# A change to a kernel

A Trainium2 kernel in raw Bass. Each change is traced through the code before it is run; then its result is given, and at the end why.

## The inputs

From the reference program:

~~~python
D_MODEL = 1024
BATCH = 1
SEQ = 512
DEPTH = 1
N_HEADS = 8
N_KV_HEADS = 2
HEAD_DIM = 64
Q_PER_KV = N_HEADS // N_KV_HEADS
ROT_DIM = HEAD_DIM // 4
ROPE_THETA = 500000.0
CMP_LEN = 32
CMP_STRIDE = 16
CMP_HIDDEN = 256
SLC_LEN = 64
SLC_TOPK = 16
WINDOW = 512
Q_BLOCK = 128
ATTN_WIDTH = N_HEADS * HEAD_DIM
KV_WIDTH = N_KV_HEADS * HEAD_DIM
SSM_WIDTH = 512
SSM_GROUP = 16
SSM_GROUPS = SSM_WIDTH // SSM_GROUP
SSM_STATE = 64
SSM_CHUNK = 128
D_FF = 2816
CONV_WIDTH = 3
EPS = 1e-6
NEG_INF = -1e30
FORCE_SCORE = 1e4
IN_SIZES = (ATTN_WIDTH, KV_WIDTH, KV_WIDTH, KV_WIDTH, KV_WIDTH, KV_WIDTH, KV_WIDTH,
            3 * N_HEADS, SSM_WIDTH, D_MODEL, D_MODEL)
IN_OFFSETS = tuple(int(v) for v in np.cumsum(IN_SIZES)[:-1])
D_IN = int(sum(IN_SIZES))
kernel_name = "hybrid_nsa_s5_convffn_block"
~~~

The reference program's inputs, by name, type and shape:

~~~text
x: float32 [1, 512, 1024]
positions: int32 [1, 512]
norm_mix: float32 [1, 1024]
w_in: float32 [1, 1024, 3864]
cmp_k_pe: float32 [1, 32, 64]
cmp_k_w1: float32 [1, 2048, 256]
cmp_k_w2: float32 [1, 256, 64]
cmp_v_pe: float32 [1, 32, 64]
cmp_v_w1: float32 [1, 2048, 256]
cmp_v_w2: float32 [1, 256, 64]
ssm_a_re: float32 [1, 32, 64]
ssm_a_im: float32 [1, 32, 64]
ssm_b_re: float32 [1, 32, 64, 16]
ssm_b_im: float32 [1, 32, 64, 16]
ssm_c_re: float32 [1, 32, 16, 64]
ssm_c_im: float32 [1, 32, 16, 64]
ssm_d: float32 [1, 512]
ssm_log_dt: float32 [1, 32]
ssm_w_glu: float32 [1, 512, 512]
w_proj_a: float32 [1, 512, 1024]
w_proj_b: float32 [1, 512, 1024]
w_out: float32 [1, 1024, 1024]
norm_ffn: float32 [1, 1024]
w_up: float32 [1, 1024, 5632]
conv_w: float32 [1, 3, 5632]
conv_b: float32 [1, 5632]
w_down: float32 [1, 2816, 1024]
norm_final: float32 [1024]
~~~

## The kernel

This version passes the check below. Parts that the changes do not touch are left out, as marked.

~~~python
from contextlib import ExitStack
import math
import numpy as np
import concourse.bass as bass
from concourse import mybir
from concourse.alu_op_type import AluOpType as ALU
ACT = mybir.ActivationFunctionType
F32 = mybir.dt.float32
F32R = mybir.dt.float32r
BF16 = mybir.dt.bfloat16
I32 = mybir.dt.int32
AX = mybir.AxisListType.X
P = 128
T = 512
D = 1024
KT = D // P
NQT = T // P
HD = 64
NKV = 2
REP = 4
NCMP = 31
NCP = 32
# ... lines 23 to 34 left out
RING = 4
# ... lines 36 to 42 left out
U_V = 0
# ... lines 44 to 48 left out
U_Q = (14, 16, 18, 21)
# ... lines 50 to 56 left out
VN = 256 + 24
CST = {}
# ... lines 59 to 61 left out
    at = 0
# ... lines 63 to 66 left out
N_CST = _columns(CST, [("ident", P), ("perm", P), ("causal", P), ("cadd", NQT * 64), ("c01", NQT * 64),
# ... lines 68 to 73 left out
    def __init__(self, eng, sem, start=0):
        self.eng, self.sem, self.n, self.reg, self.per, self.at = eng, sem, start, None, 0, 0
# ... lines 76 to 86 left out
        self.reg, self.per, self.at = reg, per, self.n
# ... lines 88 to 91 left out
def build(nc, wst, xT, cst_d, pre_d, late_d, pos_d, outT):
    with ExitStack() as ctx:
        def at(name, shape, dt, offset):
            return nc.alloc_sbuf_tensor_at(name, shape, dt, offset=offset)
        def sem(name):
            return ctx.enter_context(nc.semaphore(name))
        K = 1024
# ... lines 99 to 102 left out
        wh = at("wh", [P, RING, KT, P], F32R, B0 + 48 * K)
        wl = at("wl", [P, RING, KT, P], F32R, B0 + 64 * K)
        wf = at("wf", [P, RING, KT, P], F32, B0 + 80 * K)
        late = at("late", [P, N_LATE], F32, B0 + 96 * K)
        cst = at("cst", [P, N_CST], F32, B0 + 97 * K)
        ones = at("ones", [P, P], F32, B0 + 101 * K)
        R0 = B0 + 102 * K
        q32 = at("q32", [P, REP, T], F32, R0)
        ksh = at("ksh", [P, 2, NKV, T], F32R, R0 + 8 * K)
        ksl = at("ksl", [P, 2, NKV, T], F32R, R0 + 16 * K)
        vst = at("vst", [P, NQT, 2 * NKV, P], F32R, R0 + 24 * K)
        kch = at("kch", [P, NKV, NCP], F32R, R0 + 32 * K)
        kcl = at("kcl", [P, NKV, NCP], F32R, R0 + 32 * K + 256)
        vcs = at("vcs", [2 * NCP, NKV, P], F32R, R0 + 32 * K + 512)
        gt = at("gt", [P, NQT, 24], F32, R0 + 33 * K + 512)
        identb = at("identb", [P, P], BF16, R0 + 34 * K)
        maskb = at("maskb", [P, P], BF16, R0 + 34 * K + 256)
        R1 = R0 + 34 * K + 512
        pre = at("pre", [P, N_PRE], F32, R1)
        cosT = at("cosT", [P, T], F32, R1 + 6 * K)
        sinT = at("sinT", [P, T], F32, R1 + 8 * K)
        xr = at("xr", [P, 2, T], F32, R1 + 10 * K)
        rt = at("rt", [P, 2, T], F32, R1 + 14 * K)
# ... lines 126 to 135 stand in the diff
        bb = at("bb", [P, 2, 2, NP, GH], F32, R1 + 42 * K - 256)
        ltab = at("ltab", [P, 2, HP, TC + 1, GH], F32, R1 + 46 * K - 256)
        ttab = at("ttab", [P, 2, HP, P], F32, R1 + 55 * K - 256)
        vre = at("vre", [P, 2, HP, NC], F32, R1 + 63 * K - 256)
        uin = at("uin", [P, 2 * HP, NC], F32, R1 + 67 * K + 256)
        rtab = at("rtab", [P, 2, HP, NC], F32, R1 + 18 * K)
        w2t = at("w2t", [P, 2, HP, P], F32, B0)
        ksb = at("ksb", [GH, 2 * HP, P], F32, B0)
        mtab = at("mtab", [P, 2 * HP, P], F32, B0 + 8 * K)
        atmp = at("atmp", [P, HP * (TC + 1) * GH], F32, R1 + 63 * K - 256)
        xs = at("xs", [P, 2, 2, HP, NC], F32, R1 + 55 * K - 256)
        ysb = at("ysb", [P, 2 * HP, NC], F32, R1 + 26 * K)
        uperm = at("uperm", [P, 2, TC, NC], F32, R1 + 10 * K)
        posi = at("posi", [P, T], I32, R1 + 22 * K)
# ... lines 150 to 152 left out
        def psum(i, *dims):
            v = bank[i][:]
            if not dims:
                return v
            n = int(np.prod(dims))
            names = "abcd"[:len(dims)]
            return v[:, 0:n].rearrange(f"p ({' '.join(names)}) -> p {' '.join(names)}",
                                       **dict(zip(names, dims)))
        def c(name, rows=slice(None)):
            return cst[rows, CST[name][0]:CST[name][1]]
        def pr(name, rows=slice(None)):
            return pre[rows, PRE[name][0]:PRE[name][1]]
        def lt(name):
            return late[:, LATE[name][0]:LATE[name][1]]
        x_in = [sem(f"x_in{i}") for i in range(4)]
        pre_in, cst_in, late_in, pos_in = sem("pre_in"), sem("cst_in"), sem("late_in"), sem("pos_in")
        x_back = sem("x_back")
        w_in = [sem(f"w_in{i}") for i in range(RING)]
        w_hi, w_lo, w_used = sem("w_hi"), sem("w_lo"), sem("w_used")
        sq_ok, ss_ok = sem("sq_ok"), sem("ss_ok")
        var_ok, sd_ok = sem("var_ok"), sem("sd_ok")
        ones_ok, zero_ok = sem("ones_ok"), sem("zero_ok")
        h_ok, hh_ok, hl_ok = sem("h_ok"), sem("hh_ok"), sem("hl_ok")
        dve, act = sem("dve"), sem("act")
        ang_ok, trig_ok = sem("ang_ok"), sem("trig_ok")
        bf_ok = sem("bf_ok")
# ... lines 179 to 184 stand in the diff
        perm_ok, roped = sem("perm_ok"), sem("roped")
        kh_ok = sem("kh_ok")
        u_put = [sem(f"u_put{i}") for i in range(4)]
        u_get = sem("u_get")
        sk_ok = sem("sk_ok")
        w2_ok, tr_ok, t_ok = sem("w2_ok"), sem("tr_ok"), sem("t_ok")
        l_ok, kk_ok, kse_ok = sem("l_ok"), sem("kk_ok"), sem("kse_ok")
        m_in = sem("m_in")
        vm_ok, ve_ok, xs_ok = sem("vm_ok"), sem("ve_ok"), sem("xs_ok")
        ym_ok, ye_ok, y_put, y_in = sem("ym_ok"), sem("ye_ok"), sem("y_put"), sem("y_in")
        FEAT = [U_KC, U_VC] + [U_U + i for i in range(4)]
        FEAT += [U_KSL, U_KWN] + list(U_Q)
        place = {u: n for n, u in enumerate(FEAT)}
        rope_place = {u: n for n, u in enumerate([U_KSL, U_KWN] + list(U_Q))}
# ... lines 199 to 204 left out
        yah = at("yah", [P, REP, T], F32R, R1)
        yal = at("yal", [P, REP, T], F32R, R1 + 8 * K)
        qs = at("qs", [P, NKV, T], F32R, R1 + 16 * K)
        prob = at("prob", [P, 1280], F32, R1 + 20 * K)
        pc = at("pc", [P, NQT, NKV, NCP], F32, R1 + 31 * K)
        small = at("small", [P, 40], F32, R1 + 32 * K)
        olo = at("olo", [P, T], F32, R1 + 33 * K)
        y32 = at("y32", [P, T], F32, R1 + 35 * K)
        graw = at("graw", [P, 2 * KT, T], F32, R1 + 39 * K)
# ... lines 214 to 231 left out
        yraw = at("yraw", [P, 4, TC, NC], F32, R0)
        yg = at("yg", [P, 4, T], F32, R0 + 8 * K)
        ygh = at("ygh", [P, 4, T], F32R, R0 + 16 * K)
        ygl = at("ygl", [P, 4, T], F32R, R0 + 24 * K)
        ybh = at("ybh", [P, 4, T], F32R, R0)
        ybl = at("ybl", [P, 4, T], F32R, R1 + 16 * K)
        yb = at("yb", [P, 2, T], F32, R1 + 25 * K)
# ... lines 239 to 241 left out
        sgl = at("sgl", [P, 2, T], F32, R1 + 29 * K)
        mt = at("mt", [P, 2, 2, T], F32, R0 + 16 * K)
        mgh = at("mgh", [P, KT, T], F32R, R1 + 39 * K)
        mgl = at("mgl", [P, KT, T], F32R, R1 + 55 * K)
        sg_ok, mg_ok = sem("sg_ok"), sem("mg_ok")
        ml_ok = sem("ml_ok")
        T0 = R0 + 88 * K
        gth = at("gth", [P, UPC, T], F32R, R0)
        gtl = at("gtl", [P, UPC, T], F32R, R0 + 44 * K)
# ... lines 251 to 253 left out
        sq2 = at("sq2", [P, T], F32, R0 + 8 * K)
        acc = at("acc", [P, T], F32, R0 + 12 * K)
        acc3 = at("acc3", [P, T], F32, T0 + 4 * K)
        nt = at("nt", [P, 3, T], F32, R0 + 24 * K)
# ... lines 258 to 270 left out
        def tensor_attention_to_end(pe, ready, three):
            M = nc.tensor
# ... lines 273 to 275 left out
            pe.wait_ge(gelu_ok, 4)
# ... lines 277 to 279 left out
            with pe.Fori(0, REP, 1) as r:
                def gates_part(j, part):
# ... lines 282 to 285 left out
                    for k in range(4 * part, 4 * part + 4):
                        ins = three(psum(0), wh[:, s, k], wl[:, s, k], hh[:, k], hl[:, k], k == 0, k == KT - 1)
                    if part:
                        ins.then_inc(w_used, 1)
                def scores(i):
                    kv, b = i // 2, i % 2
                    if i == 0:
                        pe.wait_ge(q_hi, r * 2 + 2)
                        pe.wait_ge(q_lo, r * 2 + 2)
                        for t in range(NQT):
                            for kv_ in range(NKV):
                                out = psum(3)[:, 256 + 64 * t + 32 * kv_:256 + 64 * t + 32 * kv_ + 32]
                                M.matmul(out, qs[:, kv_, P * t:P * t + P], kch[:, kv_], start=True, stop=False)
                                M.matmul(out, qs[:, kv_, P * t:P * t + P], kcl[:, kv_], start=False, stop=True)
                    for tiles in BANKS:
                        for t in tiles:
# ... lines 302 to 304 left out
                            M.matmul(out, qs[:, kv, P * t:P * t + P], ksh[:, b, kv, 0:n], start=True, stop=False)
                            M.matmul(out, qs[:, kv, P * t:P * t + P], ksl[:, b, kv, 0:n], start=False, stop=False)
                            ins = M.matmul(out[:, n - P:n], identb[:], maskb[:], start=False, stop=True)
                        ins.then_inc(s_ok, 1)
                def transposes(i):
# ... lines 310 to 312 left out
                    for kt in (0, 1, 3, 2):
                        if i == 1 and kt == 2:
                            for t in range(NQT):
                                M.matmul(psum(6)[64 * (t // 2):64 * (t // 2) + 64,
                                                 256 + P * (t % 2):256 + P * (t % 2) + P],
                                         pc[:, t].rearrange("p a b -> p (a b)"), c("ident"), start=True, stop=True)
                        bk, at_ = PT_AT[kt]
                        for t in range(kt, NQT):
                            col = at_ + P * (t - kt)
                            ins = M.transpose(psum(bk)[:, col:col + P], prob[:, P_AT[t] + P * kt:P_AT[t] + P * kt + P],
                                              c("ident"))
                        if kt != 1:
                            ins.then_inc(pt_ok, 1)
                def values_product(i):
# ... lines 327 to 331 left out
                    for kt in range(NQT):
                        n = T - P * kt
                        for x_ in (pth, ptl):
                            ins = M.matmul(psum(7)[:, P * kt:T], vst[:, kt, 2 * b + kv], x_[:, PS_AT[kt]:PS_AT[kt] + n],
                                           start=(b == 0 and kt == 0 and x_ is pth), stop=False)
                    if b:
                        pe.wait_ge(pch_ok, r * 2 + 2)
                        pe.wait_ge(pcl_ok, r * 2 + 2)
                        M.matmul(psum(7), vcs[:, kv], pcth[:], start=False, stop=False)
                        M.matmul(psum(7), vcs[:, kv], pctl[:], start=False, stop=True).then_inc(o_ok, 1)
# ... lines 342 to 361 left out
            for n in range(4):
# ... lines 363 to 367 left out
                for k in range(4):
                    if n == 0:
                        pe.wait_ge(ygl_ok, k + 1)
                    ins = three(psum(n), wh[:, s, 4 * (n % 2) + k], wl[:, s, 4 * (n % 2) + k], ygh[:, k], ygl[:, k],
# ... lines 372 to 374 left out
            with pe.Fori(0, 2, 1) as b:
                for j in range(4):
# ... lines 377 to 381 left out
                    for k in range(4):
                        three(psum(4 + 2 * (j % 2)), wh[:, s, k], wl[:, s, k], yah[:, k], yal[:, k], k == 0, k == 3)
                    if j == 0:
                        pe.wait_ge(ybl_ok, 4)
                    for k in range(4):
                        ins = three(psum(5 + 2 * (j % 2)), wh[:, s, 4 + k], wl[:, s, 4 + k], ybh[:, k], ybl[:, k],
                                    k == 0, k == 3)
                    ins.then_inc(w_used, 1)
            with pe.Fori(0, 2, 1) as b:
                for j in range(4):
# ... lines 392 to 394 left out
                    for k in range(KT):
                        if j == 0:
                            pe.wait_ge(ml_ok, k + 1)
                        ins = three(psum(j % 2), wh[:, s, k], wl[:, s, k], mgh[:, k], mgl[:, k], k == 0, k == KT - 1)
# ... lines 399 to 401 left out
            M.matmul(psum(7), ones[:], acc[:], start=True, stop=True).then_inc(ss2_ok, 1)
            pe.wait_ge(glus_ok, 4)
            with pe.Fori(0, UPC // 2, 1) as b:
                for j in range(4):
# ... lines 406 to 408 left out
                    for k in range(KT):
                        if j == 0:
                            pe.wait_ge(x2l_ok, k + 1)
                        ins = three(psum(2 + j % 2), wh[:, s, k], wl[:, s, k], hh[:, k], hl[:, k], k == 0, k == KT - 1)
                    ins.then_inc(w_used, 1)
            with pe.Fori(0, 2, 1) as b:
                for o in range(4):
                    pe.wait_ge(x2_ok, b * 4 + (o + 1))
                    for m in range(3):
# ... lines 418 to 420 left out
                        for k in range(8 * m, min(8 * m + 8, UPC)):
                            if o == 0:
                                pe.wait_ge(gl_ok, k + 1)
                            ins = three(psum(o % 2), wh[:, s, k % 8], wl[:, s, k % 8], gth[:, k], gtl[:, k],
# ... lines 425 to 427 left out
            M.matmul(psum(7), ones[:], acc3[:], start=True, stop=True).then_inc(ss2_ok, 1)
        def scalar_attention_to_end(a, prep):
# ... lines 430 to 433 left out
            def prep_next(base, j, reg, per):
# ... lines 435 to 437 left out
                A.activation(wh[:, u % RING], wf[:, u % RING], ACT.Copy).then_inc(w_hi, 1)
            with a.Fori(0, REP, 1) as r:
                def exps(i):
                    for n, tiles in enumerate(BANKS):
                        a.wait_ge(mx_ok, r * 12 + (3 * i + n + 1))
                        for t in tiles:
                            bk, at_ = S_AT[t]
                            w_ = P * (t + 1)
                            A.activation(prob[:, P_AT[t]:P_AT[t] + w_], psum(bk)[:, at_:at_ + w_], ACT.Exp,
                                         bias=nmx[:, t:t + 1], scale=1.0, accum_out=sums[:, t:t + 1]).then_inc(e_ok, 1)
                def his(i):
                    for n in range(3):
                        a.wait_ge(pt_ok, r * 12 + (3 * i + n + 1))
                        if i == 1 and n == 2:
                            for half in range(2):
                                A.activation(pcth[:, 256 * half:256 * half + 256],
                                             psum(6)[64 * half:64 * half + 64, 256:512], ACT.Copy).then_inc(pch_ok, 1)
                        w_ = 256 if n == 2 else 512
                        A.activation(pth[:, 512 * n:512 * n + w_], psum(4 + n)[:, 0:w_], ACT.Copy).then_inc(pth_ok, 1)
                def gate_raw(j):
                    prep_next(U_G, j, r, 4)
                    A.activation(graw[:, bass.ds(r * 4 + j, 1), :].rearrange("p a b -> p (a b)"), psum(0),
                                 ACT.Copy).then_inc(g_ok, 1)
                def out_lo(kv):
                    a.wait_ge(o_ok, r * 2 + (kv + 1))
                    a.wait_ge(o_free, r * 2 + (kv + 1))
                    A.activation(olo[0:HD], psum(7)[HD:P], ACT.Copy).then_inc(ol_ok, 1)
                for kv in range(NKV):
                    rows = slice(64 * kv, 64 * kv + 64)
                    A.activation(qs[rows, kv, :], q32[rows, bass.ds(r, 1), :].rearrange("p a b -> p (a b)"), ACT.Copy,
# ... lines 468 to 488 left out
            for i in range(4):
                A.activation(yg[:, i].rearrange("p (c j) -> p j c", j=TC), yraw[:, i],
                             ACT.Gelu_apprx_tanh).then_inc(ygelu, 1)
                a.wait_ge(ygelu, i + 1)
                A.activation(ygh[:, i], yg[:, i], ACT.Copy).then_inc(ygh_ok, 1)
# ... lines 494 to 500 left out
            for n in range(4):
# ... lines 502 to 511 left out
                A.activation(ybh[:, n], yb[:, n % 2], ACT.Copy).then_inc(ybh_ok, 1)
# ... lines 513 to 518 left out
            with a.Fori(0, UPC // 2, 1) as b:
                for p_ in range(2):
# ... lines 521 to 525 left out
                    A.activation(gth[:, bass.ds(b * 2 + p_, 1), :].rearrange("p a b -> p (a b)"), sl[:],
                                 ACT.Copy).then_inc(gh_ok, 1)
# ... lines 528 to 532 left out
        def vector_attention_to_end(v, own, tt, ts, stt):
# ... lines 534 to 542 left out
            with v.Fori(0, REP, 1) as r:
                own.enter(r, 52)
                def maxima(i):
                    for n, tiles in enumerate(BANKS):
# ... lines 547 to 549 left out
                        for t in tiles:
                            bk, at_ = S_AT[t]
                            w_ = P * (t + 1)
                            own.inc(V.tensor_reduce(small[:, 36 + t:37 + t], psum(bk)[:, at_:at_ + w_], AX, ALU.max))
# ... lines 554 to 573 left out
                def los(i):
                    for n in range(3):
                        v.wait_ge(pth_ok, r * 12 + (3 * i + n + 1))
                        cols = slice(512 * n, 512 * n + (256 if n == 2 else 512))
                        V.tensor_tensor(ptl[:, cols], psum(4 + n)[:, 0:cols.stop - cols.start],
                                        pth[:, cols].bitcast(F32), ALU.subtract).then_inc(ptl_ok, 1)
                    if i == 1:
                        v.wait_ge(pch_ok, r * 2 + 2)
                        for half in range(2):
                            cols = slice(256 * half, 256 * half + 256)
                            V.tensor_tensor(pctl[:, cols], psum(6)[64 * half:64 * half + 64, 256:512],
                                            pcth[:, cols].bitcast(F32), ALU.subtract).then_inc(pcl_ok, 1)
# ... lines 586 to 588 left out
                def flat4(x_):
                    return x_[:].rearrange("p a b c -> p (a b c)")
                pc8 = pc[:].rearrange("p a b c -> p (a b) c")
                v.wait_ge(q_hi, r * 2 + 2)
                for kv in range(NKV):
                    rows, other = slice(64 * kv, 64 * kv + 64), slice(64 - 64 * kv, 128 - 64 * kv)
                    V.scalar_tensor_tensor(out=qs[other, kv, :], in0=flat2(q32[rows, bass.ds(r, 1), :]),
                                           scalar=HD ** -0.5, in1=qs[rows, kv, :].bitcast(F32), op0=ALU.mult,
                                           op1=ALU.subtract).then_inc(q_lo, 1)
                maxima(0)
                own.step(V.tensor_reduce(cmx, pc8, AX, ALU.max))
                V.tensor_tensor(pc8, pc8, cmx.unsqueeze(2).to_broadcast([P, 8, NCP]), ALU.subtract).then_inc(cm_ok, 1)
# ... lines 601 to 606 left out
                c4 = csum.rearrange("p (a b) -> p a b", b=NKV)
# ... lines 608 to 623 left out
                V.tensor_tensor(flat2(yal[:, bass.ds(r, 1), :]), y32[:], flat2(yah[:, bass.ds(r, 1), :]).bitcast(F32),
                                ALU.subtract).then_inc(yl_ok, 1)
            own.leave(REP)
            for i in range(4):
                v.wait_ge(ygh_ok, i + 1)
                V.tensor_tensor(ygl[:, i], yg[:, i], ygh[:, i].bitcast(F32), ALU.subtract).then_inc(ygl_ok, 1)
            for n in range(4):
# ... lines 631 to 633 left out
                V.tensor_tensor(ybl[:, n], yb[:, n % 2], ybh[:, n].bitcast(F32), ALU.subtract).then_inc(ybl_ok, 1)
            own.step(V.memset(acc[:], 0.0))
            with v.Fori(0, 2, 1) as b:
                own.enter(b, 12)
                for j in range(4):
# ... lines 639 to 648 left out
                    V.tensor_tensor(flat2(mgl[:, blk, :]), mt[:, j % 2, 0], flat2(mgh[:, blk, :]).bitcast(F32),
                                    ALU.subtract).then_inc(ml_ok, 1)
            own.leave(2)
            v.wait_ge(x_back, 16)
            with v.Fori(0, 2, 1) as b:
                own.enter(b, 12)
                for j in range(4):
# ... lines 656 to 663 left out
                    V.scalar_tensor_tensor(out=flat2(hl[:, blk, :]), in0=xb, scalar=gain,
                                           in1=flat2(hh[:, blk, :]).bitcast(F32), op0=ALU.mult,
                                           op1=ALU.subtract).then_inc(x2l_ok, 1)
# ... lines 667 to 679 left out
            with v.Fori(0, UPC // 2, 1) as b:
                own.enter(b, 10)
                def convolved(j):
                    g_ = j % 2
                    w_ = [lt("cw")[:, bass.ds(b * 12 + (3 * j + k), 1)] for k in range(3)]
# ... lines 685 to 687 left out
                    ts(cv[:, g_], raw[:, j, 2:2 + T], w_[2], ALU.mult, lt("cb")[:, bass.ds(b * 4 + j, 1)], ALU.add)
                    stt(cv[:, g_], raw[:, j, 1:1 + T], w_[1], ALU.mult, cv[:, g_], ALU.add)
                    ins = V.scalar_tensor_tensor(out=cv[:, g_], in0=raw[:, j, 0:T], scalar=w_[0], in1=cv[:, g_],
# ... lines 691 to 695 left out
                for p_ in range(2):
# ... lines 697 to 702 left out
                    V.tensor_tensor(flat2(gtl[:, blk, :]), sl[:], flat2(gth[:, blk, :]).bitcast(F32),
                                    ALU.subtract).then_inc(gl_ok, 1)
# ... lines 705 to 727 left out
            def load(u, s, back):
                if back is not None:
                    sp.wait_ge(w_lo, back)
                sp.dma_start(wf[:, s], wst[u]).then_inc(w_in[s], 16)
            for s in range(RING):
                load(s, s, None)
            with sp.Fori(1, NU // RING, 1) as b:
                for s in range(RING):
                    load(b * RING + s, s, b * RING + (s - (RING - 1)))
            for u in range(NU - NU % RING, NU):
                load(u, u % RING, u - (RING - 1))
            store_output(sp)
# ... lines 740 to 745 stand in the diff
            def split(s, hi, used):
                g.wait_ge(w_hi, hi)
                if used is not None:
                    g.wait_ge(w_used, used)
                nc.gpsimd.tensor_tensor(wl[:, s], wf[:, s], wh[:, s].bitcast(F32),
                                        ALU.subtract).then_inc(w_lo, 1)
            for s in range(RING):
                split(s, s + 1, None)
            g.wait_ge(hl_ok, KT)
            nc.gpsimd.memset(mtab[:], 0.0).then_inc(zero_ok, 1)
            with g.Fori(1, NU // RING, 1) as b:
                for s in range(RING):
# ... lines 758 to 761 left out
        def _(a):
# ... lines 763 to 765 left out
            a.dma_start(cst[:], cst_d).then_inc(cst_in, 16)
            a.dma_start(posi[:], pos_d).then_inc(pos_in, 16)
            a.dma_start(late[:], late_d).then_inc(late_in, 16)
            def prep(u):
# ... lines 770 to 772 left out
                c_hi.inc(nc.scalar.activation(wh[:, u % RING], wf[:, u % RING], ACT.Copy))
# ... lines 774 to 784 left out
            for k in range(KT):
                a.wait_ge(h_ok, k + 1)
                nc.scalar.activation(hh[:, k], x32[:, k], ACT.Copy).then_inc(hh_ok, 1)
# ... lines 788 to 790 left out
            def values():
                a.wait_ge(w_used, 3)
                for t in range(NQT):
                    nc.scalar.activation(vst[:, t, :, 0:HD], psum(2 + t)[:, 0:256].rearrange("p (c d) -> p c d", d=HD),
                                         ACT.Copy)
                    nc.scalar.activation(gt[:, t, :], psum(2 + t)[:, 256:VN], ACT.Sigmoid).then_inc(v_hi, 1)
            def stack(n):
                if n:
                    a.wait_ge(fl_ok, 1)
                for kv in range(NKV):
                    src = psum(n % 2)[64 * kv:64 * kv + 64, :]
                    nc.scalar.activation(x2[0:64, kv, :], src, ACT.Copy)
                    ins = nc.scalar.activation(x2[64:128, kv, 0:T - 1], src[:, 1:T], ACT.Copy)
# ... lines 804 to 806 left out
            def u_block(i):
                n = place[U_U + i]
                if i >= 2:
                    a.wait_ge(u_put[i - 2], 16)
                c_out.step(nc.scalar.activation(uperm[:, i % 2], psum(n % 2)[:].rearrange("p (c j) -> p j c", j=TC),
                                                ACT.Copy))
                a.dma_start(u_scr[P * i:P * i + P], uperm[:, i % 2]).then_inc(u_put[i], 16)
            def rope_block(u):
                m = rope_place[u]
                if m < 2:
                    a.wait_ge(u_put[2 + m], 16)
                else:
                    a.wait_ge(roped, m - 1)
                c_out.inc(nc.scalar.activation(xr[:, m % 2], psum(place[u] % 2), ACT.Copy))
            def flat_hi(n):
# ... lines 822 to 828 stand in the diff
                    for half in range(2):
                        ins = nc.scalar.activation(ksh[64 * half:64 * half + 64, b, kv, :],
                                                   rt[64 * kv:64 * kv + 64, 1, :], ACT.Copy)
                        ins.then_inc(kh_ok, 1)
            def u_load(hf):
                for i in range(2 * hf, 2 * hf + 2):
                    a.wait_ge(u_put[i], 16)
                if hf:
                    a.wait_ge(ym_ok, 1)
                for m in range(TC):
                    a.dma_start(uin[GH * m:GH * m + GH],
                                u_scr.rearrange("(g h) j c -> h j g c", h=GH)[:, TC - 1 - m, 16 * hf:16 * hf + 16, :]
                                ).then_inc(u_get, 16)
            def turned(n):
                a.wait_ge(tr_ok, n + 1)
                if n == 2:
                    a.wait_ge(ym_ok, 1)
                for i in range(2):
                    nc.scalar.activation(ttab[:, n % 2, 4 * i:4 * i + 4, :].rearrange("p a b -> p (a b)"),
                                         psum(3 + i), ACT.Copy).then_inc(t_ok, 1)
            def toeplitz(hf):
                a.wait_ge(kk_ok, hf + 1)
                for q in range(4):
                    nc.scalar.activation(ksb[:, 4 * q:4 * q + 4, :].rearrange("p a b -> p (a b)"),
                                         psum(5)[32 * q:32 * q + GH, :], ACT.Copy).then_inc(kse_ok, 1)
                a.wait_ge(kse_ok, 4 * hf + 4)
# ... lines 855 to 861 stand in the diff
                                ksb[:, :, 0:GH * (TC - j)]).then_inc(m_in, 16)
            def sums(hf):
                a.wait_ge(vm_ok, hf + 1)
                a.wait_ge(l_ok, hf + 1)
                for i in range(2):
                    nc.scalar.activation(vre[:, i].rearrange("p a b -> p (a b)"), psum(3 + i),
                                         ACT.Copy).then_inc(ve_ok, 1)
            def y_store(hf):
                a.wait_ge(ym_ok, hf + 1)
                if hf:
                    a.wait_ge(y_put, 16 * TC)
                else:
                    a.wait_ge(fll_ok, 2)
                for i in range(2):
                    ins = nc.scalar.activation(ysb[:, 8 * i:8 * i + 8, :].rearrange("p a b -> p (a b)"),
                                               psum(3 + i), ACT.Copy)
                    ins.then_inc(ye_ok, 1)
                a.wait_ge(ye_ok, 2 * hf + 2)
                for j in range(TC):
                    a.dma_start(y_scr.rearrange("(g h) j c -> h j g c", h=GH)[:, j, 16 * hf:16 * hf + 16, :],
# ... lines 882 to 905 stand in the diff
            after = {
                2: [values],
                3: [lambda: stack(0), lambda: flat_hi(0)],
                4: [lambda: stack(1)],
                5: [lambda: u_block(0)], 6: [lambda: u_block(1)], 7: [lambda: u_block(2), lambda: u_load(0)],
                8: [lambda: u_block(3)],
                10: [lambda: rope_block(U_KSL)],
# ... lines 913 to 919 stand in the diff
                21: [lambda: rope_block(U_Q[3]), lambda: y_store(0), lambda: u_load(1), lambda: turned(2)],
                22: [lambda: gelu(1), lambda: turned(3)],
            }
            for v in range(U_G):
                if v in after:
                    feature_done(v)
# ... lines 926 to 931 stand in the diff
            y_store(1)
            scalar_attention_to_end(a, prep)
        @block.vector
        def _(v):
            own = Count(v, dve)
            V = nc.vector
            def tt(o, x, y, op):
                own.step(V.tensor_tensor(o, x, y, op))
            def ts(o, x, s1, op1, s2=None, op2=None):
                if op2 is None:
                    own.step(V.tensor_scalar(o, x, s1, None, op1))
                else:
                    own.step(V.tensor_scalar(o, x, s1, s2, op1, op2))
# ... lines 945 to 959 left out
            ts(S["k"], S["k"], MAGIC, ALU.subtract)
# ... lines 961 to 964 left out
            ts(S["t0"], S["t0"], MAGIC, ALU.subtract)
            tt(S["t1"], S["k"], S["t0"], ALU.subtract)
# ... lines 967 to 987 left out
            def h_lo(k):
                v.wait_ge(hh_ok, k + 1)
                c_hl.inc(V.tensor_tensor(hl[:, k], x32[:, k], hh[:, k].bitcast(F32), ALU.subtract))
# ... lines 991 to 1002 left out
            ts(cosT[:], cosT[:], MAGIC, ALU.subtract)
# ... lines 1004 to 1013 left out
            own.step(V.tensor_copy(identb[:], c("ident")))
            V.tensor_copy(maskb[:], c("causal")).then_inc(bf_ok, 1)
            for t in range(NQT):
                v.wait_ge(v_hi, t + 1)
                V.tensor_tensor(vst[:, t, :, HD:P], psum(2 + t)[:, 0:256].rearrange("p (c d) -> p c d", d=HD),
                                vst[:, t, :, 0:HD].bitcast(F32), ALU.subtract).then_inc(v_lo, 1)
            def flat(n):
                v.wait_ge(out_ok, n + 1)
                if n:
                    v.wait_ge(fll_ok, 1)
                pe = pr("pev" if n else "pek").unsqueeze(2).to_broadcast([P, 16, NCMP])
                for kv in range(NKV):
                    span = x2[:, kv, :]
                    src = bass.AP(tensor=span.tensor, offset=span.offset, ap=[list(span.ap[0]), [2, 16], [16, NCMP]])
# ... lines 1028 to 1034 stand in the diff
            flat(1)
            tt(S["th"], pr("aim"), S["dt"], ALU.mult)
            ts(S["k"], S["th"], 1 / TWO_PI, ALU.mult, MAGIC, ALU.add)
            ts(S["k"], S["k"], MAGIC, ALU.subtract)
            for part in (C1, C2, C3):
                stt(S["th"], S["k"], -part, ALU.mult, S["th"], ALU.add)
            ts(S["th"], S["th"], 0.5, ALU.mult)
            tt(S["r"], S["th"], S["th"], ALU.mult)
            horner(S["s"], S["r"], [1 / math.factorial(13), -1 / math.factorial(11), f[9], -f[7], f[5], -f[3]])
            stt(S["s"], S["s"], 1.0, ALU.add, S["th"], ALU.mult)
            horner(S["co"], S["r"], [1 / math.factorial(12), -f[10], f[8], -f[6], f[4], -f[2]])
            ts(S["co"], S["co"], 1.0, ALU.add)
            stt(S["c1"], S["s"], -2.0, ALU.mult, S["s"], ALU.mult)
# ... lines 1048 to 1062 left out
            tt(S["fi"], S["fi"], S["t0"], ALU.subtract)
# ... lines 1064 to 1067 left out
            def square(zr, zi, xr_, xi):
# ... lines 1069 to 1071 left out
                tt(zr, S["t0"], S["t1"], ALU.subtract)
# ... lines 1073 to 1082 left out
            def power(lo, hi, by):
# ... lines 1084 to 1089 left out
                tt(zr, zr, prod[:, 0:n], ALU.subtract)
# ... lines 1091 to 1101 left out
            tt(bbar[:, 0], bbar[:, 0], t2, ALU.subtract)
# ... lines 1103 to 1106 left out
            for e in range(2):
                rows = slice(64 * e, 64 * e + 64)
                own.step(V.tensor_copy(bb[rows, :, e], bbar[rows]))
            def cplx(dst_r, dst_i, pr_, pi_, qr, qi, tmp, negate=False, last=own):
                tt(dst_r, pr_, qr, ALU.mult)
                tt(tmp, pi_, qi, ALU.mult)
                tt(dst_r, dst_r, tmp, ALU.subtract)
                tt(dst_i, pr_, qi, ALU.mult)
                tt(tmp, pi_, qr, ALU.mult)
                if negate:
                    last.step(V.scalar_tensor_tensor(out=dst_i, in0=dst_i, scalar=-1.0, in1=tmp, op0=ALU.mult,
                                                     op1=ALU.subtract))
                else:
                    last.step(V.tensor_tensor(dst_i, dst_i, tmp, ALU.add))
            def input_table(hf):
                pairs = slice(HP * hf, HP * hf + HP)
# ... lines 1123 to 1130 left out
            def output_table(hf):
                pairs = slice(HP * hf, HP * hf + HP)
# ... lines 1133 to 1140 left out
            def phases(hf):
                pairs = slice(HP * hf, HP * hf + HP)
                own.step(V.memset(rtab[:, 0, :, 0:1], 1.0))
                own.step(V.memset(rtab[:, 1, :, 0:1], 0.0))
                for i in range(6):
                    m = 2 ** i
                    u_ = [S[f"u{m}{x}"][:, pairs].unsqueeze(2).to_broadcast([P, HP, m]) for x in "ri"]
                    lo, hi = slice(0, m), slice(m, 2 * m)
                    cplx(rtab[:, 0, :, hi], rtab[:, 1, :, hi], rtab[:, 0, :, lo], rtab[:, 1, :, lo], u_[0], u_[1],
                         rt[:, 0].rearrange("p (a b) -> p a b", a=HP)[:, :, lo])
            def skips():
                own.step(V.memset(skip[:], 0.0))
                V.tensor_tensor(skip[0:GH], c("eye16", slice(0, GH)).unsqueeze(1).to_broadcast([GH, G, GH]),
                                pr("d", slice(0, GH)).unsqueeze(2).to_broadcast([GH, G, GH]),
                                ALU.mult).then_inc(sk_ok, 1)
            def states(hf):
# ... lines 1157 to 1165 left out
                tt(z[1], z[1], t3, ALU.subtract)
# ... lines 1167 to 1179 left out
            def rope(n, dst):
                v.wait_ge(perm_ok, n + 1)
                w = NCMP if n == ROPE_CMP else T
                src = kcs[:] if n == ROPE_CMP else xr[:, (n - (n > ROPE_CMP)) % 2]
                at_ = slice(31, None, 16) if n == ROPE_CMP else slice(None)
# ... lines 1185 to 1187 left out
            def keys_lo(b):
                v.wait_ge(kh_ok, 4 * b + 4)
                for kv in range(NKV):
                    rows, other = slice(64 * kv, 64 * kv + 64), slice(64 - 64 * kv, 128 - 64 * kv)
                    own.step(V.tensor_tensor(ksl[rows, b, kv, :], rt[rows, 1, :], ksh[rows, b, kv, :].bitcast(F32),
                                             ALU.subtract))
                    own.inc(V.tensor_copy(ksl[other, b, kv, :], ksl[rows, b, kv, :].bitcast(F32)))
                own.wait()
            def compressed_keys_lo():
                v.wait_ge(kh_ok, 12)
                for kv in range(NKV):
                    rows, other = slice(64 * kv, 64 * kv + 64), slice(64 - 64 * kv, 128 - 64 * kv)
                    own.step(V.tensor_tensor(kcl[rows, kv, 0:NCMP], rt[rows, 1, 0:NCMP],
                                             kch[rows, kv, 0:NCMP].bitcast(F32), ALU.subtract))
                    own.step(V.tensor_copy(kcl[other, kv, 0:NCMP], kcl[rows, kv, 0:NCMP].bitcast(F32)))
            def compressed_values_lo():
                v.wait_ge(cmpe_ok, 3)
                for kv in range(NKV):
                    rows = slice(NCP * kv, NCP * kv + NCMP)
                    V.tensor_tensor(vcs[rows, kv, HD:P], psum(5)[rows, 0:HD], vcs[rows, kv, 0:HD].bitcast(F32),
                                    ALU.subtract).then_inc(vc_ok, 1)
# ... lines 1209 to 1220 left out
            rope(4, rt[:, 1, 0:NCMP])
# ... lines 1222 to 1231 left out
        def _(pe):
            M = nc.tensor
            def ready(u):
                pe.wait_ge(w_lo, u + 1)
            def three(out, s_hi, s_lo, m_hi, m_lo, first, last):
                M.matmul(out, s_hi, m_hi, start=first, stop=False)
                M.matmul(out, s_hi, m_lo, start=False, stop=False)
                return M.matmul(out, s_lo, m_hi, start=False, stop=last)
            pe.wait_ge(ones_ok, 1)
            for k in range(KT):
                pe.wait_ge(sq_ok, k + 1)
                M.matmul(psum(7), ones[:], xr[:, k % 2], start=(k == 0), stop=(k == KT - 1)).then_inc(ss_ok, 1)
            for m in range(3):
                ready(U_V + m)
                for kk in range(3 if m < 2 else 2):
                    k = 3 * m + kk
                    pe.wait_ge(hl_ok, k + 1)
                    w_ = [b_[:, (U_V + m) % RING].rearrange("p a b -> p (a b)")[:, kk * VN:(kk + 1) * VN]
                          for b_ in (wh, wl)]
                    for t in range(NQT):
                        tok = slice(P * t, P * t + P)
                        ins = three(psum(2 + t)[:, 0:VN], hh[:, k, tok], hl[:, k, tok], w_[0], w_[1],
                                    k == 0, k == KT - 1)
                ins.then_inc(w_used, 1)
            def feature(u):
                n = place[u]
                ready(u)
                if n >= 2:
                    pe.wait_ge(out_ok, n - 1)
                for k in range(KT):
                    ins = three(psum(n % 2), wh[:, u % RING, k], wl[:, u % RING, k], hh[:, k], hl[:, k],
                                k == 0, k == KT - 1)
                ins.then_inc(w_used, 1)
            def compress(u, n, m):
                ready(u)
# ... lines 1267 to 1281 stand in the diff
                    pe.wait_ge(cmpe_ok, 1)
                else:
                    pe.wait_ge(kse_ok, 4)
                w2 = pr("w2v" if n else "w2k").rearrange("p (a b) -> p a b", b=HD)
                for kv in range(NKV):
                    for hc in range(2):
                        if n:
                            ins = M.matmul(psum(5)[NCP * kv:NCP * kv + NCMP, 0:HD], g32[:, hc, kv, :], w2[:, hc, :],
                                           start=(hc == 0), stop=(hc == 1))
                        else:
                            ins = M.matmul(psum(5)[64 * kv:64 * kv + 64, 0:NCMP], w2[:, hc, :], g32[:, hc, kv, :],
                                           start=(hc == 0), stop=(hc == 1))
                ins.then_inc(cmp_ok, 1)
            def partner(n):
                src = kcs[:] if n == ROPE_CMP else xr[:, (n - (n > ROPE_CMP)) % 2]
                w = NCMP if n == ROPE_CMP else T
# ... lines 1298 to 1306 left out
                M.matmul(psum(2)[:, 0:w], c("perm"), src, start=True, stop=True).then_inc(perm_ok, 1)
            def turn(n):
# ... lines 1309 to 1316 left out
                for i in range(HP):
                    ins = M.transpose(psum(3 + i // 4)[:, P * (i % 4):P * (i % 4) + P], w2t[:, n % 2, i], c("ident"))
                ins.then_inc(tr_ok, 1)
            def lag_blocks(hf):
# ... lines 1321 to 1324 left out
                for gl in range(2 * HP):
                    q, col = gl // 4, P * (gl % 4)
                    for i in range(2):
                        ins = M.matmul(psum(5)[32 * q:32 * q + GH, col:col + P],
# ... lines 1329 to 1331 left out
                    ins = M.matmul(psum(5)[32 * q:32 * q + GH, col:col + GH], c("eye16"),
                                   skip[:, 2 * HP * hf + gl, :], start=False, stop=True)
                ins.then_inc(kk_ok, 1)
            def chunk_sums(hf):
                pe.wait_ge(t_ok, 4 * hf + 4)
                pe.wait_ge(u_get, 16 * TC * (hf + 1))
                for i in range(2):
                    for gl in range(2 * HP):
                        e, hp = gl % 2, gl // 2
                        ins = M.matmul(psum(3 + i)[64 * e:64 * e + 64, NC * hp:NC * hp + NC],
                                       ttab[:, i, hp, 64 * e:64 * e + 64], uin[:, gl, :], start=True, stop=True)
                ins.then_inc(vm_ok, 1)
            def ssm_out(hf):
# ... lines 1345 to 1347 left out
                for hp in range(HP):
                    at_ = NC * (2 * hp % 8)
                    out = psum(3 + hp // 4)[:, at_:at_ + 2 * NC]
                    for i in range(2):
                        M.matmul(out, ltab[:, i, hp, 1:TC + 1, :].rearrange("p a b -> p (a b)"),
                                 xs[:, i, :, hp, :], start=(i == 0), stop=False)
                    for e in range(2):
                        ins = M.matmul(out[:, NC * e:NC * e + NC], mtab[:, 2 * hp + e, :], uin[:, 2 * hp + e, :],
                                       start=False, stop=(e == 1))
                ins.then_inc(ym_ok, 1)
            for u in [U_KC, U_VC] + [U_U + i for i in range(4)]:
                feature(u)
            compress(U_W1K[0], 0, 0)
            feature(U_KSL)
            compress(U_W1K[1], 0, 1)
            partner(0)
            feature(U_KWN)
            turn(0)
            compress(U_W1K[2], 0, 2)
            partner(1)
            feature(U_Q[0])
# ... lines 1369 to 1374 stand in the diff
            compress(U_W1V[0], 1, 0)
            compress_out(0)
            partner(3)
            feature(U_Q[2])
            compress(U_W1V[1], 1, 1)
            compress(U_W1V[2], 1, 2)
            partner(4)
            feature(U_Q[3])
            ssm_out(0)
            partner(5)
            turn(2)
# ... lines 1386 to 1391 stand in the diff
            ssm_out(1)
            tensor_attention_to_end(pe, ready, three)
def _blocks(w):
    return w.reshape(-1, P, w.shape[1]).transpose(1, 0, 2)
def _pack(i):
    g = {n: np.asarray(a) for n, a in i.items()}
    w_in = g["w_in"][0]
    off = np.cumsum([0, 512] + 6 * [128] + [24, 512, 1024, 1024])
    q0, kc0, vc0, ks0, vs0, kw0, vw0, ng0, u0, ga0, gb0 = off[:11]
    wst = np.zeros((NU, P, KT * P), np.float32)
    def put(u, a, at=0):
        a = np.asarray(a).reshape(P, -1)
        wst[u][:, at:at + a.shape[1]] = a
    wb = _blocks(w_in)
    gates = [ng0 + (kv * REP + r) * 3 + br for br in range(3) for r in range(REP) for kv in range(NKV)]
# ... lines 1407 to 1411 left out
    for r, u in enumerate(U_Q):
        cols = np.r_[[q0 + (kv * REP + r) * HD + d for kv in range(NKV) for d in range(HD)]]
# ... lines 1414 to 1424 left out
    rows = [(kv * REP + r) * HD + d for r in range(REP) for kv in range(NKV) for d in range(HD)]
    pa, pb = _blocks(g["w_proj_a"][0][rows]), _blocks(g["w_proj_b"][0])
    wo, up, dn = _blocks(g["w_out"][0]), _blocks(g["w_up"][0]), _blocks(g["w_down"][0])
    for o in range(KT):
        cols = slice(P * o, P * o + P)
# ... lines 1430 to 1437 left out
    cst = np.zeros((P, N_CST), np.float32)
    def cput(name, a):
        a = np.asarray(a, np.float32).reshape(np.shape(a)[0], -1)
        cst[:a.shape[0], CST[name][0]:CST[name][1]] = a
    cput("ident", np.eye(P))
    perm = np.zeros((P, P))
    for kv in range(NKV):
# ... lines 1445 to 1451 left out
    ok = (np.arange(NCP)[None, None, :] * 16 + 31 <= t) & (np.arange(NCP) < NCMP)
    ok = np.broadcast_to(ok[:, :, None, :], (P, NQT, NKV, NCP))
# ... lines 1454 to 1488 left out
    return {"wst": wst.reshape(NU, P, KT, P), "xT": xT, "cst": cst, "pre": pre, "late": late, "pos": pos}
_DT = {"pos": I32}
_ORDER = ("wst", "xT", "cst", "pre", "late", "pos")
# ... lines 1492 to 1504 left out
~~~

## The check

Each version is built for the chip and then run in the instruction-level simulator with its race detector on. The run must end, and the outputs must be finite and agree with the reference within bounds. A version can fail by a data race, a semaphore race, a deadlock, NaN or inf, wrong values, a read of memory that it has not written, or a refusal by the build. The simulator fills memory that was never written with NaN and refuses most reads of bytes that still belong to an earlier tile.

## Change 1, to the kernel above

~~~diff
--- before.py
+++ after.py
@@ -126,10 +126,11 @@
         skip = at("skip", [P, G, GH], F32, R1 + 22 * K)
         x2 = at("x2", [P, NKV, T], F32, R1 + 18 * K)
         fl32 = at("fl32", [P, 16, NKV, NCMP], F32, R1 + 26 * K)
-        flh = at("flh", [P, 16, NKV, NCMP], F32R, R1 + 30 * K)
-        fll = at("fll", [P, 16, NKV, NCMP], F32R, R1 + 34 * K)
+        flh = at("flh", [P, 17, NKV, NCMP], F32R, R1 + 26 * K + 3968)
+        fll = at("fll", [P, 17, NKV, NCMP], F32R, R1 + 26 * K + 3968 + 4216)
+        htok = [at("htok0", [NKV * NCMP, 256], F32, R0 + 6 * K), at("htok1", [NKV * NCMP, 256], F32, R1 + 26 * K + 3968)]
         kcs = at("kcs", [P, NCMP], F32, R0 + 33 * K + 896)
-        g32 = at("g32", [P, 2, NKV, NCMP], F32, R1 + 38 * K)
+        g32 = at("g32", [P, 2, NKV, NCMP], F32, R1 + 5568)
         sm = at("sm", [P, 32, NP], F32, R1 + 38 * K + 512)
         pw = at("pw", [P, 2, TC + 1, NP], F32, R1 + 40 * K + 512)
         bbar = at("bbar", [P, 2, NP, GH], F32, R1 + 24 * K)
@@ -179,6 +180,7 @@
         v_hi, v_lo = sem("v_hi"), sem("v_lo")
         out_ok = sem("out_ok")
         fl_ok, flh_ok, fll_ok = sem("fl_ok"), sem("flh_ok"), sem("fll_ok")
+        hid_ok, hidt_ok = sem("hid_ok"), sem("hidt_ok")
         gelu_ok = sem("gelu_ok")
         vc_ok = sem("vc_ok")
         cmp_ok, cmpe_ok = sem("cmp_ok"), sem("cmpe_ok")
@@ -740,6 +742,8 @@
         @block.gpsimd
         def _(g):
             nc.gpsimd.memset(ones[:], 1.0).then_inc(ones_ok, 1)
+            for x_ in (flh, fll):
+                nc.gpsimd.memset(x_[:, 16].bitcast(F32), 0.0).then_inc(zero_ok, 1)
             nc.gpsimd.memset(kch[:].bitcast(F32), 0.0).then_inc(zero_ok, 1)
             nc.gpsimd.memset(kcl[:].bitcast(F32), 0.0).then_inc(zero_ok, 1)
             nc.gpsimd.memset(vcs[:].bitcast(F32), 0.0).then_inc(zero_ok, 1)
@@ -822,7 +826,7 @@
                 a.wait_ge(fl_ok, n + 1)
                 if n:
                     a.wait_ge(w_used, U_W1K[3] + 1)
-                nc.scalar.activation(flh[:], fl32[:], ACT.Copy).then_inc(flh_ok, 1)
+                nc.scalar.activation(flh[:, 0:16], fl32[:], ACT.Copy).then_inc(flh_ok, 1)
             def keys(b):
                 a.wait_ge(roped, b + 1)
                 for kv in range(NKV):
@@ -855,7 +859,7 @@
                 if hf:
                     a.wait_ge(ym_ok, 1)
                 else:
-                    a.wait_ge(zero_ok, 4)
+                    a.wait_ge(zero_ok, 6)
                 for m in range(TC):
                     j = TC - 1 - m
                     a.dma_start(mtab[GH * m:GH * m + GH, :, GH * j:P],
@@ -882,24 +886,27 @@
                                 ysb[GH * j:GH * j + GH]).then_inc(y_put, 16)
             def gelu(n):
                 a.wait_ge(w_used, (U_W1V if n else U_W1K)[3] + 1)
+                nc.scalar.activation(htok[n][:], psum(6)[0:NKV * NCMP, 0:256], ACT.Gelu_apprx_tanh).then_inc(hid_ok, 1)
+            def hidden(n):
+                a.wait_ge(hidt_ok, n + 1)
                 if n:
                     a.wait_ge(cmp_ok, 1)
                 for i in range(2):
-                    nc.scalar.activation(g32[:, i].rearrange("p a b -> p (a b)"), psum(6 + i)[:, 0:62],
-                                         ACT.Gelu_apprx_tanh).then_inc(gelu_ok, 1)
+                    nc.scalar.activation(g32[:, i].rearrange("p a b -> p (a b)"), psum(7)[:, 62 * i:62 * i + 62],
+                                         ACT.Copy).then_inc(gelu_ok, 1)
             def kcmp_out():
                 a.wait_ge(cmp_ok, 1)
                 nc.scalar.activation(kcs[:], psum(5)[:, 0:NCMP], ACT.Copy).then_inc(cmpe_ok, 1)
             def kcmp_hi():
                 a.wait_ge(roped, ROPE_CMP + 1)
-                a.wait_ge(zero_ok, 3)
+                a.wait_ge(zero_ok, 5)
                 for kv in range(NKV):
                     for half in range(2):
                         nc.scalar.activation(kch[64 * half:64 * half + 64, kv, 0:NCMP],
                                              rt[64 * kv:64 * kv + 64, 1, 0:NCMP], ACT.Copy).then_inc(kh_ok, 1)
             def vcmp_hi():
                 a.wait_ge(cmp_ok, 2)
-                a.wait_ge(zero_ok, 3)
+                a.wait_ge(zero_ok, 5)
                 for kv in range(NKV):
                     nc.scalar.activation(vcs[NCP * kv:NCP * kv + NCMP, kv, 0:HD],
                                          psum(5)[NCP * kv:NCP * kv + NCMP, 0:HD], ACT.Copy).then_inc(cmpe_ok, 1)
@@ -913,7 +920,7 @@
                 12: [lambda: rope_block(U_KWN), lambda: turned(0), lambda: keys(0)],
                 14: [lambda: rope_block(U_Q[0]), lambda: turned(1), lambda: keys(1)],
                 15: [lambda: gelu(0), lambda: flat_hi(1)],
-                16: [lambda: rope_block(U_Q[1])],
+                16: [lambda: rope_block(U_Q[1]), lambda: hidden(0)],
                 17: [lambda: sums(0), lambda: toeplitz(0), kcmp_out],
                 18: [lambda: rope_block(U_Q[2])],
                 20: [kcmp_hi],
@@ -926,6 +933,7 @@
                     for f in after[v]:
                         f()
                 prep(v + RING)
+            hidden(1)
             sums(1)
             vcmp_hi()
             toeplitz(1)
@@ -1028,7 +1036,7 @@
                     (c_fl if kv else own).step(V.tensor_tensor(fl32[:, :, kv, :], src, pe, ALU.add))
             def flat_lo(n):
                 v.wait_ge(flh_ok, n + 1)
-                V.tensor_tensor(fll[:], fl32[:], flh[:].bitcast(F32), ALU.subtract).then_inc(fll_ok, 1)
+                V.tensor_tensor(fll[:, 0:16], fl32[:], flh[:, 0:16].bitcast(F32), ALU.subtract).then_inc(fll_ok, 1)
             c_fl, c_w2, c_l, c_xs, c_roped = (Count(v, s_) for s_ in (fl_ok, w2_ok, l_ok, xs_ok, roped))
             flat(0)
             flat_lo(0)
@@ -1267,15 +1275,22 @@
                 if m == 0:
                     pe.wait_ge(fll_ok, n + 1)
                     if n:
-                        pe.wait_ge(gelu_ok, 2)
+                        pe.wait_ge(hid_ok, 1)
+                    else:
+                        pe.wait_ge(zero_ok, 2)
                 for i in range(4):
-                    for hc in range(2):
-                        w_ = [b_[:, u % RING].rearrange("p a b -> p (a b)")[:, 256 * i + P * hc:256 * i + P * hc + P]
-                              for b_ in (wh, wl)]
-                        x_ = [b_[:, 4 * m + i].rearrange("p a b -> p (a b)") for b_ in (flh, fll)]
-                        ins = three(psum(6 + hc)[:, 0:62], w_[0], w_[1], x_[0], x_[1], m == 0 and i == 0,
-                                    m == 3 and i == 3)
+                    w_ = [b_[:, u % RING].rearrange("p a b -> p (a b)")[:, 256 * i:256 * i + 256] for b_ in (wh, wl)]
+                    x_ = [b_[:, 4 * m + i:4 * m + i + 2].rearrange("p c a b -> p (c a b)") for b_ in (flh, fll)]
+                    ins = three(psum(6)[0:4 * NCMP, 0:256], x_[0], x_[1], w_[0], w_[1], m == 0 and i == 0,
+                                m == 3 and i == 3)
                 ins.then_inc(w_used, 1)
+            def compress_turn(n):
+                pe.wait_ge(hid_ok, n + 1)
+                rows = slice(0, NKV * NCMP)
+                for i in range(2):
+                    ins = M.matmul(psum(7)[:, 62 * i:62 * i + 62], htok[n][:, P * i:P * i + P],
+                                   cst[rows, CST["ident"][0]:CST["ident"][0] + NKV * NCMP], start=True, stop=True)
+                ins.then_inc(hidt_ok, 1)
             def compress_out(n):
                 pe.wait_ge(gelu_ok, 2 * n + 2)
                 if n:
@@ -1369,6 +1384,7 @@
             turn(1)
             compress(U_W1K[3], 0, 3)
             lag_blocks(0)
+            compress_turn(0)
             feature(U_Q[1])
             partner(2)
             chunk_sums(0)
@@ -1386,6 +1402,7 @@
             compress(U_W1V[3], 1, 3)
             turn(3)
             partner(6)
+            compress_turn(1)
             chunk_sums(1)
             compress_out(1)
             lag_blocks(1)
~~~

### Trace

1. The hunks, in order.
 - Layout: `flh` and `fll` grow to 17 chunks and move to R1+26K+3968 and 4216 bytes beyond it. `htok[0]` is put at R0+6K and `htok[1]` at the start of `flh`. `g32` moves to R1+5568.
 - Semaphores: `hid_ok` and `hidt_ok` are new.
 - GpSimd: chunk 16 of `flh` and `fll` is zeroed, with two more `zero_ok` increments.
 - `flat_hi` writes chunks 0:16. The mtab wait goes from 4 to 6.
 - `gelu` now writes `htok[n]` from psum(6). `hidden` copies psum(7) to `g32`. The `kcmp_hi` and `vcmp_hi` waits go from 3 to 5.
 - Schedule: `hidden(0)` in slot 16, `hidden(1)` after the loop.
 - `flat_lo` handles chunks 0:16.
 - `compress` writes psum(6)[0:124, 0:256]. `compress_turn` writes psum(7).
 - PE order: `compress_turn(0)` after `lag_blocks(0)`, `compress_turn(1)` after `partner(6)`.

2. Sizes in bytes from R1. `fl32` is 16·2·31·4 = 3968, so it spans 26624..30592. `flh` is 17·62·4 = 4216, so 30592..34808. `fll` is 34808..39024. `sm` starts at 38K+512 = 39424, so it is clear. `g32` is 496 bytes, 5568..6064, below `cosT` at 6144. Whether `pre` ends by 5568 depends on N_PRE, whose lines are left out. `htok[1]` is 1024 bytes, 30592..31616, on partitions 0..61.

3. Does another buffer reach past 30592? `ysb` is [P, 2·HP, NC] at R1+26K. The gap between `ltab` (46K-256) and `ttab` (55K-256) gives 2·HP·(TC+1)·GH·4 = 9216. With GH = 16 and two halves covering 32 groups, HP = 8 and TC = 8, so NC = 512/8 = 64. `ysb` is then 16·64·4 = 4096 bytes, 26624..30720. Before the change `flh` began exactly at 30720. Now `ysb[:, 15, 32:64]` shares 128 bytes with the first 32 words of both `flh` and `htok[1]`.

4. Does `ysb` against `flh` race? `y_store(0)` writes after `a.wait_ge(ym_ok, 1)` and `a.wait_ge(fll_ok, 2)`. The shared words lie in `flh[:, 0]`. PE reads chunk 0 for the values only in `compress(U_W1V[0], 1, 0)` with i = 0, before `ssm_out(0)` in program order. The Trainium skill's tensor-engine page says MATMULs start and complete in order, so `ym_ok` covers that read. The vector read in `flat_lo(1)` is covered by `fll_ok` 2. This pair closes.

5. Does `ysb` against `htok[1]` race? In slot 21 the scalar queue runs `y_store(0)`: copies into `ysb`, `a.wait_ge(ye_ok, 2)`, then eight transfers from `ysb[GH * j:GH * j + GH]`, each `.then_inc(y_put, 16)`. j = 0..3 read partitions 0..63, all columns, including 30592..30720. Next come `u_load(1)`, waiting on `u_put` and `ym_ok`, and `turned(2)`, waiting on `tr_ok` 3 and `ym_ok` 1. Slot 22 runs `gelu(1)`: `a.wait_ge(w_used, U_W1V[3] + 1)`, then a write of `htok[1][:]` on partitions 0..61. The printed waits between issue and write never name `y_put`.

6. Can another chain order them? `w_used` at that value comes from PE finishing `compress(U_W1V[3], 1, 3)`, which needs weights and `fll_ok`, not the y transfers. The first printed wait on `y_put` is in `y_store(1)`, after the loop. Issue from the same scalar queue proves nothing: the skill's DMA page says the author's ordering is the full completion semaphore. Lines inside `prep` and `feature_done` are left out, but nothing printed ties them to `y_put`. So the DMA reads of `ysb[0:62, 15, 32:64]` and the ACT write of `htok[1][0:62, 0:32]` are unordered. If the write comes first, a corrupt y also goes to `y_scr`.

7. Is the other end of that overlap ordered? `y_store(1)` rewrites `ysb` after `ym_ok` 2, which follows `ssm_out(1)`, later on PE than `compress_turn(1)`. That direction closes.

8. Does `htok[0]` clash with `q32`? `q32` slot 3 spans R0+6144..8192, and `htok[0]` takes its first 1024 bytes. Slot 3 belongs to the last query block, roped after `partner(6)`. `compress_turn(0)` is much earlier on PE, so its reads finish before `perm_ok` 7. Closed for the printed users.

9. Does the new product give the right hidden rows? The stationary operand is two adjacent chunks, 124 columns; the moving operand is 256 columns, a 1024-byte output in one bank. Rows 0..61 receive chunk 4m+i, as wanted. Rows 62..123 receive the next chunk and are never read. At m = 3, i = 3 chunk 16 is read; GpSimd zeroed it and `zero_ok` 2 is awaited. `flat_hi` and `flat_lo` leave it intact.

10. Do the zero counts fit? The order is `flh`, `fll`, `kch`, `kcl`, `vcs`, `mtab`: 2 for the pads, 5 through `vcs`, 6 with `mtab`. The waits of 5 and 6 agree.

11. Are psum(6) and psum(7) ordered? `compress(..., 1, 0)` waits `hid_ok` 1 before restarting psum(6). `compress_turn(1)` waits `hid_ok` 2, whose ACT instruction follows the `hidden(0)` reads of psum(7) on a strict FIFO. Its two outputs occupy columns 0..123, and the second start clears bits, not the first block's data. `hidden(1)` waits `cmp_ok` 1 before rewriting `g32`. Closed.

12. Is there a cycle? `compress_turn(0)` needs `gelu(0)` from slot 15 and precedes `feature(U_Q[1])`, on whose slot `hidden(0)` runs. `hidden(1)` needs `compress_turn(1)`, which needs `gelu(1)` in slot 22. `compress_out(1)` follows `hidden(1)`. No printed cycle appears.

13. Weighing: the 17-chunk layout saves 128 bytes by abutting `fl32` and slides under the tail of `ysb`. The `flh` reads survive that, but the `htok[1]` write meets y transfers still in flight with no completion wait. This is unordered on every schedule, and no printed line closes it. The unseen end of `pre` is a lesser doubt. The forecast is a data race on those 128 bytes.

Verdict before the run: it fails with a data race (chance of passing: 8 in 100).

### Result

The version was refused by the build.

~~~text
AssertionError: SBUF tensor fll_77 offset=190968 not aligned to 32
  line 1518, in kernel: _program(nc, arrays)
  line 1512, in _program: build(nc, *args, out)
  line 130, in build: fll = at("fll", [P, 17, NKV, NCMP], F32R, R1 + 26 * K + 3968 + 4216)
  line 95, in at: return nc.alloc_sbuf_tensor_at(name, shape, dt, offset=offset)
~~~

## Trying a fix

The build places `fll` at 190968 and demands a multiple of 32; 190968 = 5967·32 + 24. Subtracting 4216, 3968 and 26·1024 puts R1 at 156160, which is aligned, as is `flh` at 186752. The change's distance 4216 = 131·32 + 24 is the fault: 17 chunks of 248 bytes are packed without padding. The other printed offsets of the change, including 5568 = 174·32, are aligned. A repair needs a distance of 4224. Starting `flh` at R1+30K gives 30720..34936 and `fll` 34944..39160, still below `sm` at 39424. This place is chosen because, with `htok1` moved along, it also clears the end of `ysb` at 30720, the unordered overlap of steps 5 and 6.

~~~diff
--- before.py
+++ after.py
@@ -127,7 +127,7 @@
         x2 = at("x2", [P, NKV, T], F32, R1 + 18 * K)
         fl32 = at("fl32", [P, 16, NKV, NCMP], F32, R1 + 26 * K)
-        flh = at("flh", [P, 17, NKV, NCMP], F32R, R1 + 26 * K + 3968)
-        fll = at("fll", [P, 17, NKV, NCMP], F32R, R1 + 26 * K + 3968 + 4216)
-        htok = [at("htok0", [NKV * NCMP, 256], F32, R0 + 6 * K), at("htok1", [NKV * NCMP, 256], F32, R1 + 26 * K + 3968)]
+        flh = at("flh", [P, 17, NKV, NCMP], F32R, R1 + 30 * K)
+        fll = at("fll", [P, 17, NKV, NCMP], F32R, R1 + 30 * K + 4224)
+        htok = [at("htok0", [NKV * NCMP, 256], F32, R0 + 6 * K), at("htok1", [NKV * NCMP, 256], F32, R1 + 30 * K)]
         kcs = at("kcs", [P, NCMP], F32, R0 + 33 * K + 896)
         g32 = at("g32", [P, 2, NKV, NCMP], F32, R1 + 5568)
~~~

Both bases are now multiples of 32, and 264 bytes remain between `fll` and `sm`. `htok1` spans 30720..31744, so the `y_put` transfers from `ysb` no longer meet its write. The remaining risks are the end of `pre` against `g32` at R1+5568, left-out users of the pad bytes that GpSimd zeroes early, and left-out waits on `zero_ok`. The printed orders and counts agree, so passing is more likely than not. Chance of passing: 77 in 100.

The patched version passed the check.

The pass confirms that the build accepts the new offsets and that the check finds no other fault. The patch cures the refusal, giving up only the abutment of `fl32`, `flh` and `fll`. "A repair needs a distance of 4224" is too narrow: any larger multiple of 32 that fits would also meet the alignment. Moving `fll` alone to R1+34816, a distance of 4224 from the unmoved `flh`, would lift the refusal but keep the `ysb` overlap. The `ysb` overlap, called "unordered" though `prep` is left out, was not tested alone. The patched version was not run on a chip.

## Why change 1 failed

The rule that decides the case comes from the build's message: a tensor placed by `alloc_sbuf_tensor_at` starts at a multiple of 32 bytes. The Trainium skill's SBUF page has an operand start at a multiple of its element size, 4 here; the builder's demand on a tensor's place is stricter. Before the change `fll` stood at R1+34K, on a whole KiB from an aligned base, and no tensor's byte size entered its address.

On a chip. The build refuses this version, so no program exists and nothing reaches a chip.

The trace in hindsight. The ranges in step 2 are right, but the step stopped short. It computed "`fll` is 34808..39024" and found it clear of `sm`, without asking whether the build accepts that start. The irregular addend was visible before the run: step 1 recorded it, step 2 added it in, and no step tested its alignment.

Step 13 and the verdict went wrong. They forecast a data race although a refusal at allocation precedes any execution, and step 13's "unordered on every schedule" is stronger than the printed lines allow, since the bodies of `prep` and `feature_done` are left out. The overlap itself recounts correctly: `ysb` ends at 30720 and `htok[1]` began at 30592. The race is likely, but no run reached it.

To carry over. For every SBUF tensor placed by `alloc_sbuf_tensor_at`, take the offset modulo 32 as well as checking for overlap, above all where a tensor's byte size enters the offset; from an aligned base, 17·62·4 = 4216 fails where the rounded 4224 passes.
